# A change to a kernel

A Trainium2 kernel in raw Bass. Each change is traced through the code before it is run; then its result is given, and at the end why.

## The inputs

From the reference program:

~~~python
D_MODEL = 1024
BATCH = 1
SEQ = 512
DEPTH = 2
D_BRANCH = 512
M_HEADS = 4
M_HEAD_DIM = D_BRANCH // M_HEADS
M_CHUNK = 64
M_CONV = 4
R_BLOCKS = 8
R_BLOCK_DIM = D_BRANCH // R_BLOCKS
R_CONV = 4
R_C = 8.0
A_HEADS = 8
A_HEAD_DIM = D_BRANCH // A_HEADS
IDX_HEADS = 8
IDX_DIM = 64
TOPK_MAX = 256
Q_BLOCK = 128
ROPE_THETA = 10000.0
D_FF = 3 * D_MODEL
FFN_CONV = 3
EPS = 1e-6
IN_SPLITS = (
    2 * D_BRANCH,
    D_BRANCH,
    D_BRANCH,
    M_HEADS,
    M_HEADS,
    D_BRANCH,
    D_BRANCH,
    D_BRANCH,
    D_BRANCH,
    D_BRANCH,
    IDX_HEADS * IDX_DIM,
    IDX_DIM,
    IDX_HEADS,
    3 * D_MODEL,
)
N_IN = sum(IN_SPLITS)
CHUNK = 64
D_RWKV = D_MODEL // 2
HEAD_SIZE = 64
N_HEADS = D_RWKV // HEAD_SIZE
D_DECAY_LORA = max(32, int(round(1.8 * D_MODEL ** 0.5 / 32)) * 32)
D_AAA_LORA = max(32, int(round(1.8 * D_MODEL ** 0.5 / 32)) * 32)
D_MV_LORA = max(32, int(round(0.7 * D_MODEL ** 0.5 / 32)) * 32)
D_POOL = D_MODEL // 2
N_MOD = 6 * D_MODEL
def setup_inputs(seed=0):
    out = dict(first_inputs(seed))
    for name, value in second_inputs(seed + 1).items():
        if name != "x":
            out[name + "_2"] = value
    return out
def setup_inputs(seed=0):
    import zlib
    import numpy as np
    out = dict(_drawn_inputs(seed))
    spreads = {}
    factors = {'mlstm_conv_b': 5.5,
     'mlstm_i_bias': 64.0,
     'mlstm_norm': 5.305,
     'rglru_b_a': 44.713,
     'rglru_b_x': 23.775,
     'ffn_conv_b': 3.239,
     'norm_final': 2.729,
     'v_down_2': 2.987,
     'mu_v_2': 7.021,
     'w_up_2': 8.0,
     'a0_2': 8.0,
     'v0_2': 64.0,
     'v_up_2': 2.956,
     'k_k_2': 15.22,
     'k_a_2': 4.192,
     'lnx_g_2': 10.987,
     'lnx_b_2': 60.595,
     'pool_scale_2': 9.388,
     'norm_ffn': 4.118,
     'norm2_g_2': 3.491}
    for name, (base, spread) in spreads.items():
        noise = np.random.default_rng([zlib.crc32(name.encode()), seed]).standard_normal(out[name].shape)
        drawn = base * np.exp(spread * noise) if base else spread * noise
        out[name] = __import__('jax').numpy.asarray(drawn.astype(out[name].dtype))
    for name, factor in factors.items():
        out[name] = (out[name] * factor).astype(out[name].dtype)
    return out
~~~

## The kernel

This version passes the check below. Parts that the changes do not touch are left out, as marked.

~~~python
import math
from collections import namedtuple
from contextlib import ExitStack, contextmanager
import numpy as np
import concourse.bass as bass
from concourse import mybir
FP32 = mybir.dt.float32
FP32R = mybir.dt.float32r
ALU = mybir.AluOpType
ACT = mybir.ActivationFunctionType
AX = mybir.AxisListType
P = 128
D = 1024
S = 512
DEPTH = 2
KD = D // P
# ... lines 17 to 19 left out
SLOT = 256
# ... lines 21 to 31 left out
CH = 64
# ... lines 33 to 38 left out
def constants():
# ... lines 40 to 43 left out
    cols = {}
    cols["ident"] = (p == c)
    cols["ones"] = np.ones((P, P))
# ... lines 47 to 92 left out
        last = [n for n in nums if n + 1 not in nums]
# ... lines 94 to 108 left out
        self.core = core
# ... lines 110 to 177 left out
        after = self.sections[at + len(names):at + len(names) + 1] if more else []
# ... lines 179 to 193 left out
class Kernel:
    SQ, NTMP, RSTD, ROWS = 17, 12, 14, 27
# ... lines 196 to 204 left out
        self.core = core = Core(nc, ctx)
# ... lines 206 to 210 left out
        self.cols = core.sb("param_cols", [P, 2, P])
# ... lines 212 to 218 left out
        self.ps = ctx.enter_context(nc.psum_tensor("banks", [P, 8, S], FP32))
# ... lines 220 to 226 left out
    def c(self, name):
        a, b = CONST_COLS[name]
        return self.const[:, a:b]
# ... lines 230 to 238 left out
    def params(self, bank=5):
        nc, core, ps = self.nc, self.core, self.ps
# ... lines 241 to 270 left out
    def pe_feature(self, pe, u, spent=None, between=None, done=0, order=range(KD), ready=None):
        ring, hi, lo = self.ring, self.hi, self.lo
        for s in (0, 1):
# ... lines 274 to 276 left out
            for t in (0, 1):
# ... lines 278 to 282 left out
                for at, k in enumerate(order):
                    cols = slice(t * P, t * P + P)
# ... lines 285 to 303 left out
    def pe_token(self, pe, u):
        ring, hi, lo = self.ring, self.hi, self.lo
        for s in (0, 1):
# ... lines 307 to 309 left out
            for tt in range(ST):
                if s == 0:
                    pe.wait_ge(ring.bank_free[tt], u)
                rows = slice(tt * P, tt * P + P)
# ... lines 314 to 326 left out
    def sq(self, i):
        return self.arena[:, self.SQ + i % 4, :]
    def square_act(self, act, n, i, m, pairs=True):
# ... lines 330 to 336 left out
        self.nc.scalar.activation(self.sq(slot), self.x[:, m, :], ACT.Square).then_inc(n.squared, 1)
    def six_dve(self, dve, n, j):
        def add(to, other):
            self.nc.vector.tensor_tensor(self.sq(to), self.sq(to), self.sq(other), ALU.add).then_inc(n.pair, 1)
# ... lines 341 to 351 left out
    def sum_columns(self, pe, n, sq, cols, first, last):
# ... lines 353 to 355 left out
        for t in range(ST):
            ins = self.nc.tensor.matmul(self.ps[:, 4 + t, 0:w], sq[:, t * P:t * P + P], cols,
                                        start=first, stop=last)
        return ins
    def sum_slot(self, pe, n, slot, first, last):
        return self.sum_columns(pe, n, self.sq(slot), self.c("ones")[:, 0:1], first, last)
    def spread_pe(self, pe, n, rstd, bank, wait=True):
# ... lines 363 to 415 left out
    def pe_first(self, pe, u, n):
        ring, nc, hi, lo = self.ring, self.nc, self.hi, self.lo
        for s in (0, 1):
# ... lines 419 to 421 left out
            for k in range(KD):
                if s == 0:
                    pe.wait_ge(n.hi, k + 1)
                for t in (0, 1):
                    b, cols = 2 * s + t, slice(t * P, t * P + P)
# ... lines 427 to 432 left out
                for t in (0, 1):
                    b, cols = 2 * s + t, slice(t * P, t * P + P)
# ... lines 435 to 438 left out
    def pe_first_plain(self, pe, u, n, order, sums, spread):
        ring, nc, hi, lo = self.ring, self.nc, self.hi, self.lo
        for s in (0, 1):
# ... lines 442 to 444 left out
            for at, k in enumerate(order):
                if s == 0:
                    pe.wait_ge(n.hi, at + 1)
                for t in (0, 1):
                    b, cols = 2 * s + t, slice(t * P, t * P + P)
# ... lines 450 to 455 left out
                for t in (0, 1):
                    b, cols = 2 * s + t, slice(t * P, t * P + P)
# ... lines 458 to 465 left out
    def pe_first_scaled(self, pe, u, n, order, between, spent):
        ring, nc, hi, lo = self.ring, self.nc, self.hi, self.lo
        for s in (0, 1):
# ... lines 469 to 471 left out
            for at, k in enumerate(order):
                if s == 0:
                    pe.wait_ge(n.hi, at + 1)
                for t in (0, 1):
                    b, cols = 2 * s + t, slice(t * P, t * P + P)
# ... lines 477 to 482 left out
                for t in (0, 1):
                    b, cols = 2 * s + t, slice(t * P, t * P + P)
# ... lines 485 to 492 left out
    def pe_next_normalised(self, pe, u, n, order):
        ring, hi, lo = self.ring, self.hi, self.lo
        for s in (0, 1):
# ... lines 496 to 501 left out
            for at, t in steps:
                b, k, cols = 2 * s + t, order[at], slice(t * P, t * P + P)
# ... lines 504 to 511 left out
    def pe_second_plain(self, pe, u, order, spent):
        ring, hi, lo = self.ring, self.hi, self.lo
        for s in (0, 1):
# ... lines 515 to 520 left out
            for at, t in steps:
                b, k, cols = 2 * s + t, order[at], slice(t * P, t * P + P)
# ... lines 523 to 535 left out
    def merge(self, srcs, gate, acc_at, prod_at, out, first_bank=None, last_gates=None, conditions=None):
        nc, core, ring, ps, A = self.nc, self.core, self.ring, self.ps, self.arena
# ... lines 538 to 568 left out
        def pe_part(pe):
            for b in range(n_br):
# ... lines 571 to 574 left out
                for s in (0, 1):
# ... lines 576 to 578 left out
                    for t in range(4):
# ... lines 580 to 587 left out
                        cols = slice(t * P, t * P + P)
# ... lines 589 to 594 left out
        def dve_part(dve):
            def lo_of(b):
                dve.wait_ge(y_hi, b + 1 - first_made)
                hl = slice(4 * (b % 2), 4 * (b % 2) + 4)
# ... lines 599 to 634 left out
class Outer:
# ... lines 636 to 653 left out
    def at(self, i, s):
        return slice(self.base + 2 * s, self.base + 2 * s + self.width(i))
# ... lines 656 to 662 left out
    def slot_pe(self, pe, i, s, first, left=None):
# ... lines 664 to 669 left out
        for kk in range(width):
            op = self.base + 2 * s + kk
            for m in (self.first_order if first and kk == 0 else range(KD)):
                if first and kk == 0:
                    self.bank_ready(pe, m)
                cols = slice(m * P, m * P + P)
# ... lines 676 to 683 left out
    def last_pe(self, pe, between):
# ... lines 685 to 689 left out
        for n, m in enumerate(self.order):
            cols = slice(m * P, m * P + P)
# ... lines 692 to 703 left out
        last = self.pairs - 1
# ... lines 705 to 750 left out
    def add_dve(self, dve, n):
        k, m = self.k, self.order[n]
        if n == KD - 1:
            dve.wait_ge(k.ring.done[1], self.u0 + self.pairs)
        else:
            dve.wait_ge(self.tile_ok, n + 1)
        x = k.x[:, m, :]
        if n == 0 and self.x_ready is not None:
            self.x_ready(dve)
        if self.gate is None:
            i = k.nc.vector.tensor_tensor(x, x, k.ps[:, m, :], ALU.add)
        else:
            i = k.nc.vector.scalar_tensor_tensor(x, k.ps[:, m, :], self.gate(m), x, ALU.mult, ALU.add)
        i.then_inc(self.n.x, 1)
# ... lines 765 to 768 left out
    def norm(self, gain, shift=None, both=False):
# ... lines 770 to 792 left out
        def dve_part(dve):
            self.dve(dve)
            for i in range(KD):
                self.add_dve(dve, i)
# ... lines 797 to 808 left out
    def plain(self, gain, root_wide, conditions=None, places=range(KD)):
# ... lines 810 to 813 left out
        def sums(pe):
            pe.wait_ge(n.pair, 7)
            for t in range(ST):
                last = k.nc.tensor.matmul(k.ps[:, 4, t:t + 1], k.sq(0)[:, t * P:t * P + P], k.c("ones")[:, 0:1],
# ... lines 818 to 836 left out
        def dve_part(dve):
# ... lines 838 to 850 left out
            for i in range(KD):
                self.add_dve(dve, i)
# ... lines 853 to 869 left out
    def scaled(self, gain, shift, root_wide, column_sums, column_at, shift_sums):
        k, n, last_u, last = self.k, self.n, self.u0 + self.pairs, self.pairs - 1
        nc, ps = k.nc, k.ps
# ... lines 873 to 875 left out
        def sums(pe):
            pe.wait_ge(sums_ok, 2)
            for j in range(4):
                nc.tensor.matmul(ps[:, 4, 4 + j:5 + j], column_sums[:, j * P:j * P + P], k.c("ones")[:, 0:1],
                                 start=True, stop=True)
            pe.wait_ge(n.pair, 7)
            for t in range(ST):
                ins = nc.tensor.matmul(ps[:, 4, t:t + 1], k.sq(0)[:, t * P:t * P + P], k.c("ones")[:, 0:1],
# ... lines 884 to 901 left out
        def dve_part(dve):
# ... lines 903 to 911 left out
            for i in range(KD):
                self.add_dve(dve, i)
# ... lines 914 to 928 left out
    def norm_twice(self, nxt):
        k, n, last_u = self.k, self.n, self.u0 + self.pairs
        ps, nc = k.ps, k.nc
        r1, r12 = (k.token_cols(j) for j in (0, 1))
        roots = k.arena[:, k.RSTD, 0:2 * ST]
        def sums(pe, i):
            pe.wait_ge(n.squared, i + 1)
            k.sum_columns(pe, n, k.sq(i), nxt.sum_cols[:, self.order[i], :], i == 0, i == KD - 1).then_inc(n.summed, 1)
# ... lines 937 to 957 left out
        def dve_part(dve):
            self.dve(dve)
            for i in range(KD):
                self.add_dve(dve, i)
# ... lines 962 to 981 left out
class First(Kernel):
    AQ, AK, AV, QI, KI, SC, YB, T = 0, 4, 8, 12, 16, 17, 21, 25
# ... lines 984 to 1040 left out
    def token_half(self, pe, u, s, between={}):
# ... lines 1042 to 1044 left out
        for tt in range(ST):
            if s == 0:
                pe.wait_ge(ring.bank_free[tt], u)
            rows = slice(tt * P, tt * P + P)
# ... lines 1049 to 1058 left out
    def top_rounds(self, dve, qt, r0, r1):
        A, w, best = self.arena, (qt + 1) * P, self.small[:, 0:8]
        total = A[:, self.SC + qt, 0:w]
        left = A[:, self.SC, S - w:S] if qt < 3 else A[:, self.AV + 2, 0:w]
        for r in range(r0, r1):
            src = total if r == 0 else left
# ... lines 1065 to 1068 left out
        if r1 == TOP_K // 8:
            self.nc.vector.tensor_scalar(total, left, TAKEN / 2, NEG, ALU.is_ge, ALU.mult)
    def branch_inputs(self, n, rope_dram, small_dram, before, after=None, raw=None, late=None):
        nc, core, ring, ps, A = self.nc, self.core, self.ring, self.ps, self.arena
# ... lines 1073 to 1101 left out
        rows_ok, aw_t = sem("gate_rows"), sem("index_weights_t")
# ... lines 1103 to 1116 left out
        cent, sq_ok, var_ok, std_ok, y_ok, yt, yt_used = (sem("centred"), sem("squared"), sem("var"), sem("std"),
# ... lines 1118 to 1168 left out
        def spent_pe(pe):
# ... lines 1170 to 1174 left out
            for k in range(KD):
                for t in (0, 1):
                    cols = slice(t * P, t * P + P)
# ... lines 1178 to 1183 left out
        def aw_pe(pe):
            pe.wait_ge(rows_ok, 2 if late else 1)
# ... lines 1186 to 1189 left out
        def am_pe(pe):
            pe.wait_ge(am_rows, 1)
            for tt in range(ST):
                cols = slice(tt * P, tt * P + P)
# ... lines 1194 to 1197 left out
        def index_pe(pe, qt, hs):
            w = (qt + 1) * P
            for h in hs:
# ... lines 1201 to 1207 left out
                rows = slice(64 * (h % 2), 64 * (h % 2) + 64)
# ... lines 1209 to 1235 left out
        def lru_pe(pe, j):
# ... lines 1237 to 1239 left out
            for q in (0, 1):
                r = slice(64 * q, 64 * q + 64)
# ... lines 1242 to 1356 left out
        def lru_gates_act(act, j):
# ... lines 1358 to 1362 left out
            for m, name in ((0, "lru_ba"), (1, "lru_bx")):
                for q in (0, 1):
                    r = slice(64 * q, 64 * q + 64)
# ... lines 1366 to 1372 left out
        def square_act(act, h):
            act.wait_ge(cent, h + 1)
            nc.scalar.activation(A[:, self.MK + h, :], A[:, self.MQ + h, :], ACT.Square).then_inc(sq_ok, 1)
# ... lines 1376 to 1387 left out
        def act_part(act):
# ... lines 1389 to 1400 left out
            act.drain().then_inc(rows_ok, 1)
# ... lines 1402 to 1513 left out
        def forget_dve(dve):
# ... lines 1515 to 1518 left out
            else:
                dve.wait_ge(rows_ok, 1)
# ... lines 1521 to 1545 left out
        def index_sum(dve, qt, hs):
            w = (qt + 1) * P
            total = A[:, self.SC + qt, 0:w]
            for h in hs:
# ... lines 1550 to 1552 left out
                if h == 0:
                    ts_(total, relu[c % 2][:, 0:w], g, None, ALU.mult).then_inc(relu_used, 1)
                else:
                    stt_(total, relu[c % 2][:, 0:w], g, total, ALU.mult, ALU.add).then_inc(relu_used, 1)
                dve.drain()
            if hs[-1] == A_HEADS - 1:
                diag = total[:, qt * P:qt * P + P]
# ... lines 1560 to 1609 left out
        def var_dve(dve, h):
            v = stat[:, 4 * h:4 * h + 4]
            dve.wait_ge(sq_ok, h + 1)
# ... lines 1613 to 1664 left out
        def dve_part(dve):
# ... lines 1666 to 1679 left out
            if late:
# ... lines 1681 to 1687 left out
                dve.wait_ge(rows_ok, 1)
                tt_(aw_rows, aw_rows, late.root_wide[64:72, :], ALU.mult).then_inc(rows_ok, 1)
# ... lines 1690 to 1807 left out
    def gates_attention(self):
        nc, core, ring, ps, A = self.nc, self.core, self.ring, self.ps, self.arena
# ... lines 1810 to 1817 left out
        total = self.small[:, 66:98]
        SC = 64 ** -0.5
# ... lines 1820 to 1854 left out
        def score_pe(pe, n0, p):
# ... lines 1856 to 1859 left out
            for h in (2 * p, 2 * p + 1):
                r = slice(64 * (h % 2), 64 * (h % 2) + 64)
# ... lines 1862 to 1920 left out
        def att_act(act, n0):
            qt = order[n0]
            n = (qt + 1) * P
            for h in range(A_HEADS):
                c = n0 * A_HEADS + h
                act.wait_ge(negmax, c + 1)
                nc.scalar.activation(prob[c % 2][:, 0:n], prob[c % 2][:, 0:n], ACT.Exp, bias=mx[:, c % 2:c % 2 + 1],
                                     scale=SC, accum_out=total[:, c:c + 1]).then_inc(p_sum, 1)
# ... lines 1929 to 1971 left out
        def att_dve(dve, n0):
# ... lines 1973 to 1992 left out
            tot = total[:, n0 * A_HEADS:(n0 + 1) * A_HEADS]
# ... lines 1994 to 2055 left out
    def ffn_up(self, late, conditions, mod_at, params, down):
# ... lines 2057 to 2061 left out
        nc, core, ring, ps, A = self.nc, self.core, self.ring, self.ps, self.arena
# ... lines 2063 to 2098 left out
        def act_part(act):
# ... lines 2100 to 2116 left out
            def turn(i, more=True):
                if more:
                    act.wait_ge(ada_used, i + 1)
                    conditions.load(act, i)
                for t in (0, 1):
                    self.wait_tile(act, i + u, t)
                    nc.scalar.activation(pad[t][:, 3:3 + S], ps[:, t, :], ACT.Copy)\
                        .then_inc(ring.bank_free[t], 1)
                    act.drain().then_inc(pad_ok, 1)
                self.schedule.hi(act, i + (u + 1), 0)
                gelu(act, i)
            turn(2, False)
            self.schedule.hi(act, u + 3, 1)
            with act.Fori(3, LAST) as i:
                turn(i)
                self.schedule.hi(act, i + (u + 1), 1)
            turn(LAST, False)
# ... lines 2134 to 2228 left out
        down.bank_ready, down.first_order = bank_ready, (0, 1, 6, 7, 2, 3, 4, 5)
# ... lines 2230 to 2247 left out
        self.down = Outer(self, "d_", "down", 6, hidden, cut=True)
# ... lines 2249 to 2278 left out
        down = self.down
# ... lines 2280 to 2286 left out
        down = self.down
# ... lines 2288 to 2293 left out
class Second(Kernel):
# ... lines 2295 to 2298 left out
    KB_TM, V_TM, BB_TM = 40, 32, 44
# ... lines 2300 to 2370 left out
        nc, core, ring, ps, A = self.nc, self.core, self.ring, self.ps, self.arena
# ... lines 2372 to 2534 left out
    def prepare(self, v_first):
        nc, core, ring, ps, A = self.nc, self.core, self.ring, self.ps, self.arena
# ... lines 2537 to 2542 left out
        sq_ok, ss, root, rk_ok, bonus, bv_ok = (sem("key_sq"), sem("key_ss"), sem("key_root"), sem("rk"),
# ... lines 2544 to 2573 left out
        def pe_part(pe):
# ... lines 2575 to 2579 left out
            for j in range(4):
                c = slice(j * P, j * P + P)
# ... lines 2582 to 2595 left out
                pe.wait_ge(sq_ok, j + 1)
# ... lines 2597 to 2656 left out
        def dve_part(dve):
# ... lines 2658 to 2661 left out
            for j in range(4):
# ... lines 2663 to 2666 left out
                tt_(T[2], kk, kk, ALU.mult).then_inc(sq_ok, 1)
# ... lines 2668 to 2710 left out
    def halves(self, h):
        return slice(64 * h, 64 * h + 64)
# ... lines 2713 to 2722 left out
    def scan(self):
        nc, core, ps, A = self.nc, self.core, self.ps, self.arena
# ... lines 2725 to 2748 left out
        cols = lambda cc, pr: slice((cc * NP + pr) * CH, (cc * NP + pr) * CH + CH)
        quarter = lambda pr: slice(pr * CH, pr * CH + CH)
        upper = lambda pr: slice(256 + pr * CH, 256 + pr * CH + CH)
# ... lines 2752 to 2754 left out
        narrow = lambda pr: slice(pr * CH, pr * CH + CH // 2)
        narrow_upper = lambda pr: slice(256 + pr * CH, 256 + pr * CH + CH // 2)
        def pe_part(pe):
            def key_products(g, cc, pr, bank, left):
                tok = slice((2 * g + cc) * CH, (2 * g + cc) * CH + CH)
# ... lines 2760 to 2775 left out
            def output(g, cc, pr):
                tok = slice((2 * g + cc) * CH, (2 * g + cc) * CH + CH)
# ... lines 2778 to 2783 left out
            def right_side(g, cc, pr):
                tok = slice((2 * g + cc) * CH, (2 * g + cc) * CH + CH)
# ... lines 2786 to 2840 left out
            def turn(n):
                src, _, g = TURNS[n]
                pe.wait_ge(tm_used, n + 3)
                self.turn_tokens(src, g, 4 + n % 2).then_inc(tm_turned, 1)
            start_products(0)
            outer_products(0)
            turn(0)
            for g in range(-1, 3):
# ... lines 2849 to 2854 left out
                for n in range(LAST + 1):
# ... lines 2856 to 2862 left out
                    if g < 0:
                        turn((1, 3, 5, 6, 7)[n])
# ... lines 2865 to 2882 left out
                    if g < 0:
                        if n < 2:
                            turn(2 * n + 2)
# ... lines 2886 to 2977 left out
        def dve_part(dve):
# ... lines 2979 to 3024 left out
            def turn(cc):
                nc.vector.transpose(XX[cc][:, 0:256], XX[cc][:, 256:512]).then_inc(xt_ok, 1)
# ... lines 3027 to 3031 left out
            for g in range(-1, 3):
# ... lines 3033 to 3036 left out
                for n in range(LAST):
# ... lines 3038 to 3052 left out
                    for cc in (0, 1):
                        turn(cc)
# ... lines 3055 to 3069 left out
    def mixed(self):
        nc, core, ring, ps, A = self.nc, self.core, self.ring, self.ps, self.arena
        u = self.u0["gates_a"] + 1
        sem = core.sem
        cent, sq_ok, var_ok, root, y_ok, yt, y_out = (sem("centred"), sem("sq_tm"), sem("var"), sem("std"),
# ... lines 3075 to 3077 left out
        sq = self.tiles(self.V_TM, 4).rearrange("p g (u n) -> p (g u) n", n=CH)
# ... lines 3079 to 3101 left out
        def act_part(act):
            act.wait_ge(cent, 1)
            nc.scalar.activation(sq, y, ACT.Square).then_inc(sq_ok, 1)
# ... lines 3105 to 3122 left out
        def dve_part(dve):
# ... lines 3124 to 3130 left out
            dve.wait_ge(sq_ok, 1)
            nc.vector.tensor_reduce(stat, sq, AX.X, ALU.add)
# ... lines 3133 to 3152 left out
    def shift_sums(self, dve, s):
# ... lines 3154 to 3160 left out
        total = self.arena[:, 16, s * SLOT:s * SLOT + SLOT]
        last = nc.vector.tensor_scalar(total, w[:, 0, :], self.shift2(0), None, ALU.mult)
        for k in range(1, KD):
            dve.drain()
            last = nc.vector.scalar_tensor_tensor(total, w[:, k, :], self.shift2(k), total, ALU.mult, ALU.add)
        return last
    def gate_up(self, late, params, down):
        nc, core, ring, ps, A = self.nc, self.core, self.ring, self.ps, self.arena
# ... lines 3169 to 3183 left out
        def act_part(act):
            def turn(i):
                for t in (0, 1):
                    self.wait_tile(act, i + u, t)
                    act.wait_ge(used, i * 2 + (t + 1))
                    nc.scalar.activation(g[t], ps[:, t, :], ACT.Silu).then_inc(silu_ok, 1)
                self.schedule.hi(act, i + (u + 1), 0)
# ... lines 3191 to 3202 left out
            with act.Fori(1, LAST) as i:
                turn(i)
                self.schedule.hi(act, i + (u + 1), 1)
            turn(LAST)
# ... lines 3207 to 3217 left out
                dve.wait_ge(n.hi, KD + at + 1)
                stt_(self.lo[:, order[at], :], normed[at], shift(order[at]), self.hi[:, order[at], :].bitcast(FP32),
                     ALU.add, ALU.subtract).then_inc(n.lo, 1)
            def product(i, t):
                self.wait_tile(dve, i + u, 2 + t)
                dve.wait_ge(silu_ok, i * 2 + (t + 1))
                dst = A[:, bass.ds(i * 2 + (self.HID + t), 1), :].rearrange("p a n -> p (a n)")
                nc.vector.tensor_tensor(dst, ps[:, 2 + t, :], g[t], ALU.mult).then_inc(used, 1)
                dve.sem_inc(ring.bank_free[t], 1)
                dve.drain().then_inc(ring.bank_free[2 + t], 1)
            dve.wait_ge(root_ok, 1)
            normalised(0)
            normalised(1)
            for t in (0, 1):
                self.wait_tile(dve, u, t)
                tt_(g[t], ps[:, t, :], root_wide, ALU.mult).then_inc(rooted_ok, 1)
                dve.drain().then_inc(ring.bank_free[t], 1)
            self.schedule.lo(dve, u + 1, 0)
            for at in range(KD):
                lower(at)
                if at + 2 < KD:
                    normalised(at + 2)
            for t in (0, 1):
                self.wait_tile(dve, u, 2 + t)
                tt_(up[t], ps[:, 2 + t, :], root_wide, ALU.mult).then_inc(ring.bank_free[2 + t], 1)
            self.schedule.lo(dve, u + 1, 1)
            dve.drain()
            for t in (0, 1):
                dve.wait_ge(silu_ok, t + 1)
                stt_(A[:, self.HID + t, :], up[t], column(2 + t), g[t], ALU.add, ALU.mult).then_inc(used, 1)
            with dve.Fori(1, LAST) as i:
                self.schedule.lo(dve, i + (u + 1), 0)
                for t in (0, 1):
                    product(i, t)
                self.schedule.lo(dve, i + (u + 1), 1)
            self.schedule.lo(dve, u + LAST + 1, 0)
            if params:
                params.dve(dve)
            product(LAST, 0)
            for s in (0, 1):
                down.lo(dve, 0, s)
            product(LAST, 1)
            self.schedule.lo(dve, u + LAST + 1, 1)
        def bank_ready(pe, m):
            if m < 4:
                pe.wait_ge(ring.bank_free[m], u + LAST + 1)
            elif m == 5 and params:
                pe.wait_ge(params.cols_ok, 1)
        down.bank_ready = bank_ready
        return Parts(None, pe_part, act_part, dve_part)
    def output(self, down, out):
        nc, core, ps, A = self.nc, self.core, self.ps, self.arena
        sem = core.sem
        x_ok, sq_ok, sq_sum, scaled = sem("f_x"), sem("f_squared"), sem("f_sq_sum"), sem("f_scaled")
        ss_ok, r_ok, rows_ok, left_ok, right_ok, out_done = (sem("f_sum"), sem("f_rstd"), sem("f_rows"), sem("f_left"),
                                                            sem("f_right"), sem("out_done"))
        mean_ok, root_ok = sem("f_mean"), sem("f_root")
        total = A[:, self.RSTD, :]
        rstd = self.small[:, 0:ST]
        y = A[:, 0:8, :].rearrange("p (t k) n -> p t (k n)", t=ST)
        down.order = list(range(KD))
        down.n = down.n._replace(x=x_ok)
        def sp_part(sp):
            for t in range(ST):
                sp.wait_ge(left_ok, t + 1)
                sp.wait_ge(right_ok, t + 1)
                sp.dma_start(out[0, t * P:t * P + P, :], y[:, t, :]).then_inc(out_done, 16)
            sp.wait_ge(out_done, 16 * ST)
        def turn(pe, m, ts):
            for t in ts:
                last = nc.tensor.transpose(ps[:, m // 4 * 4 + t, m % 4 * P:m % 4 * P + P],
                                           self.x[:, m, t * P:t * P + P], self.c("ident"))
            return last
        def pe_part(pe):
            def between(i):
                if i == 5:
                    pe.wait_ge(scaled, 4)
                    turn(pe, 0, range(4))
                    turn(pe, 1, range(4))
                if i == 6:
# ... lines 3298 to 3311 stand in the diff
            last.then_inc(rows_ok, 1)
        def act_part(act):
            down.act(act)
            for m in range(KD):
                act.wait_ge(x_ok, m + 1)
                if m >= 2:
                    act.wait_ge(sq_sum, m - 1)
                nc.scalar.activation(self.sq(m % 2), self.x[:, m, :], ACT.Square).then_inc(sq_ok, 1)
                nc.scalar.activation(self.x[:, m, :], self.x[:, m, :], ACT.Copy, scale=self.col("gain", m))\
                    .then_inc(scaled, 1)
            act.wait_ge(mean_ok, 1)
            nc.scalar.activation(rstd, rstd, ACT.Sqrt).then_inc(root_ok, 1)
            act.wait_ge(r_ok, 1)
            for t in range(ST):
                nc.scalar.activation(y[:, t, 0:512], ps[:, t, :], ACT.Copy, scale=rstd[:, t:t + 1])\
                    .then_inc(left_ok, 1)
        def dve_part(dve):
            down.dve(dve)
            def total_of(m):
                dve.wait_ge(sq_ok, m + 1)
                if m == 0:
                    i = nc.vector.tensor_copy(total, self.sq(0))
                else:
# ... lines 3335 to 3345 stand in the diff
            nc.vector.reciprocal(rstd, rstd)
            dve.drain().then_inc(r_ok, 1)
            for t in range(ST):
                if t == 3:
                    dve.wait_ge(rows_ok, 1)
                nc.vector.tensor_scalar(y[:, t, 512:1024], ps[:, 4 + t, :], rstd[:, t:t + 1], None, ALU.mult)\
                    .then_inc(right_ok, 1)
        return Parts(sp_part, pe_part, act_part, dve_part)
    def front(self, nxt, out_dram=None):
        out = Outer(self, "o_", "w_out", 2, lambda i, s: self.tiles(8 + 4 * i + 2 * s, 2),
                    gate=lambda m: self.mod[:, 16 + m:17 + m])
        mixed = self.mixed()
        merge = self.merge([self.KK, self.R], lambda b, m: self.gate_tile(8 * b + m), 8, 44, out,
                           first_bank=lambda pe, m: pe.wait_ge(self.core.sem("y_affine"), m - 3))
        out.bank_ready = merge.bank_ready
        x_in = self.core.sem("x_in")
        out.x_ready = lambda dve: dve.wait_ge(x_in, 16)
        n1, late = out.scaled(self.gain2, self.shift2, self.arena[:, 15, :], self.arena[:, 16, :], self.small[:, 4:8],
                              self.shift_sums)
        def hidden(i, s):
            if isinstance(i, int) and i == 0:
                return self.tiles(self.HID + s, 1)
            return self.arena[:, bass.ds(i * 4 + (self.HID + 2 * s - 2), 2), :]
        self.down = Outer(self, "e_" if nxt else "last_", "down_first", 6, hidden, first=1, gate=lambda m: self.mod[:, 40 + m:41 + m],
                          cut=nxt is not None)
        params = nxt.params() if nxt else None
        up = self.gate_up(late, params, self.down)
        after = self.down.early() if nxt else self.output(self.down, out_dram)
        def sp_part(sp):
            mixed.sp(sp)
            self.load(sp, ["branch", "branch_a"])
            merge.first_done(sp)
            sp.wait_ge(self.core.sem("x_kept"), 16)
            sp.dma_start(self.x[:, :, :], self.kept_x).then_inc(x_in, 16)
            sp.wait_ge(self.core.sem("branch_lo"), 1)
            sp.dma_start(self.up_copy, self.schedule.section(self.u0["gu"]).src(0, 1)[0][1])\
                .then_inc(self.core.sem("up_copy_in"), 16)
            self.load(sp, ["w_out"])
            if params:
                params.sp(sp)
            self.load(sp, ["gu", "down_first", "down"], more=False)
            if after.sp:
                after.sp(sp)
        def pe_part(pe):
            mixed.pe(pe)
            merge.pe(pe)
            n1.pe(pe)
            up.pe(pe)
            after.pe(pe)
        def act_part(act):
            mixed.act(act)
            merge.act(act)
            n1.act(act)
            up.act(act)
            after.act(act)
        def dve_part(dve):
            mixed.dve(dve)
            if params:
                params.clear(dve)
            merge.dve(dve)
            n1.dve(dve)
            up.dve(dve)
            after.dve(dve)
        return Parts(sp_part, pe_part, act_part, dve_part)
    def back_scan(self, nxt, pool_w, lora_w, v_first):
        down = self.down
        down.settle()
        norm = down.norm(nxt.gain1, nxt.shift1, both=True)
        return joined(Parts(lambda sp: nxt.load_first(sp, "lora"), *norm[1:]),
                      nxt.inputs(down.n, pool_w, lora_w, lambda sp: sp.wait_ge(down.n.lo, KD)),
                      nxt.prepare(v_first), nxt.scan())
def joined(*parts):
    def of(name):
        def part(eng):
            for p in parts:
                if p._asdict()[name] is not None:
                    p._asdict()[name](eng)
        return part
    return Parts(of("sp"), of("pe"), of("act"), of("dve"))
def emit(core, block, *parts, last=False):
    whole = joined(*parts)
    stage, passed = core.stages, core.sem("ring_passed")
    @block.sync
    def _(sp):
        if stage:
            sp.wait_ge(passed, 5 * stage)
        whole.sp(sp)
        if not last:
# ... lines 3434 to 3513 left out
        core = f[0].core
# ... lines 3515 to 3527 left out
    nc, core, ps, A = k.nc, k.core, k.ps, k.arena
# ... lines 3529 to 3531 left out
    ss_ok, mean_ok, root_ok, diag_ok, x_t = (core.sem("x_ss"), core.sem("x_mean"), core.sem("x_root"),
                                             core.sem("x_diag"), core.sem("x_t"))
# ... lines 3534 to 3707 left out
~~~

## The check

Each version is built for the chip and then run in the instruction-level simulator with its race detector on. The run must end, and the outputs must be finite and agree with the reference within bounds. A version can fail by a data race, a semaphore race, a deadlock, NaN or inf, wrong values, a read of memory that it has not written, or a refusal by the build. The simulator fills memory that was never written with NaN and refuses most reads of bytes that still belong to an earlier tile.

## Change 1, to the kernel above

~~~diff
--- before.py
+++ after.py
@@ -3298,14 +3298,19 @@
                     turn(pe, 2, range(4))
                     turn(pe, 3, range(4))
             down.pe(pe, between)
-            for m in range(4, KD):
-                pe.wait_ge(scaled, m + 1 if m > 6 else 7)
-                last = turn(pe, m, range(3))
-            pe.wait_ge(sq_sum, KD)
+            pe.wait_ge(scaled, KD - 1)
+            for m in range(4, KD - 1):
+                turn(pe, m, range(3))
+            pe.wait_ge(sq_sum, KD - 1)
+            pe.wait_ge(sq_ok, KD)
             for t in range(ST):
-                last = nc.tensor.matmul(ps[:, 7, t:t + 1], total[:, t * P:t * P + P], self.c("ones")[:, 0:1],
-                                        start=True, stop=True)
+                cols = slice(t * P, t * P + P)
+                nc.tensor.matmul(ps[:, 7, t:t + 1], total[:, cols], self.c("ones")[:, 0:1], start=True, stop=False)
+                last = nc.tensor.matmul(ps[:, 7, t:t + 1], self.sq((KD - 1) % 2)[:, cols], self.c("ones")[:, 0:1],
+                                        start=False, stop=True)
             last.then_inc(ss_ok, 1)
+            pe.wait_ge(scaled, KD)
+            turn(pe, KD - 1, range(3))
             pe.wait_ge(r_ok, 1)
             for m in range(4, KD):
                 last = turn(pe, m, (3,))
@@ -3335,11 +3340,12 @@
                     dve.drain()
                     i = nc.vector.tensor_tensor(total, total, self.sq(m % 2), ALU.add)
                 i.then_inc(sq_sum, 1)
-            for m in range(KD):
+            for m in range(KD - 1):
                 down.add_dve(dve, m)
                 if m:
                     total_of(m - 1)
-            total_of(KD - 1)
+            total_of(KD - 2)
+            down.add_dve(dve, KD - 1)
             dve.wait_ge(ss_ok, 1)
             nc.vector.tensor_scalar(rstd, ps[:, 7, 0:ST], 1.0 / D, EPS, ALU.mult, ALU.add).then_inc(mean_ok, 1)
             dve.wait_ge(root_ok, 1)
~~~

### Trace

1. The diff, hunk by hunk.
 - Hunk 1a, `pe_part` of `output`: one `pe.wait_ge(scaled, KD - 1)` replaces the per-m waits. Turns of m = 4, 5, 6 for t = 0..2 go to PSUM banks 4, 5, 6. The turn of m = 7 leaves this place.
 - Hunk 1b: the wait on `sq_sum` falls from 8 to 7, and a wait `sq_ok >= 8` is new.
 - Hunk 1c: each column t of bank 7 becomes a two-matmul accumulation, `total` then `self.sq(1)`.
 - Hunk 1d: after `last.then_inc(ss_ok, 1)` come `pe.wait_ge(scaled, KD)` and `turn(pe, KD - 1, range(3))`, which writes banks 4, 5, 6.
 - Hunk 2, `dve_part`: the loop runs m = 0..6, then `total_of(6)`, then `down.add_dve(dve, 7)`. `total_of(7)` is gone.

2. Hunk 1a. Does the turn of m = 4..6 overwrite banks still to be added into x? `turn` writes `ps[:, m // 4 * 4 + t, ...]`, so m = 4, t = 0 is bank 4, columns 0:128; m = 6, t = 2 is bank 6, columns 256:384. Those banks are read by `add_dve` for m = 4, 5, 6. `scaled >= 7` means that ACT's Copy of m = 6 has completed, and ACT passed `act.wait_ge(x_ok, 7)` before it. `x_ok` is raised by `i.then_inc(self.n.x, 1)`, since `down.n` takes `x=x_ok`, so adds 0..6 are complete. Banks 4..6 are free, and x[:, 4..6] hold their scaled values. The wait covers both.

3. Hunk 1b and the DVE loop, run by hand.
 - m = 0: `add_dve(0)`, x_ok = 1.
 - m = 1: `add_dve(1)`, x_ok = 2; `total_of(0)` waits `sq_ok >= 1`, copies sq(0), sq_sum = 1.
 - m = 4: `add_dve(4)`, x_ok = 5; `total_of(3)`, sq_sum = 4.
 - m = 6: `add_dve(6)`, x_ok = 7; `total_of(5)`, sq_sum = 6.
 - Then `total_of(6)` waits `sq_ok >= 7`, adds sq(0), sq_sum = 7.
 - Then `add_dve(7)` waits `ring.done[1]`, x_ok = 8.
 
 ACT at m = 6 needs x_ok 7 and sq_sum 5; at m = 7 it needs x_ok 8 and sq_sum 6. Both values are reached without any step that waits on ACT's m = 7. The PE's `sq_sum >= 7` equals the new final count of 7. No cycle appears in these counts.

4. Is sq(1) right when the PE reads it? `(KD - 1) % 2` is 1, and ACT writes m = 7 into `self.sq(7 % 2)`, the same slot. The previous contents, m = 5, were consumed by `total_of(5)`, and ACT waited `sq_sum >= 6` before overwriting them. `pe.wait_ge(sq_ok, KD)` stands before the read. No printed later write to that slot occurs in `act_part`. The sum is therefore squares 0..6 in `total` plus square 7, all eight of them.

5. Bank 7 before the sums. `add_dve(7)` reads `k.ps[:, 7, :]`. `sq_ok >= 8` follows ACT's `x_ok >= 8`, which follows completion of that add, so the matmuls into `ps[:, 7, t:t + 1]` start after the read.

6. The accumulation. For each t, the first matmul has `start=True` and the next one, into the same column, has `start=False`. The Trainium skill's PSUM page says that a first matmul clears the bits of the whole bank in its quadrants but not the data. The pair for t = 0 is finished before the pair for t = 1 clears bits, so column 0 keeps its value. No two groups are open at once. Operands are SBUF slices of 128 columns with a one-column `ones`, the same form as the replaced matmul.

7. Hunk 1d: who reads banks 4, 5, 6 afterwards, and what orders that reader after the turn of m = 7? The reader is DVE:
 `nc.vector.tensor_scalar(y[:, t, 512:1024], ps[:, 4 + t, :], rstd[:, t:t + 1], ...)`.
 Only t = 3 has a wait: `if t == 3: dve.wait_ge(rows_ok, 1)`. For t = 0, 1, 2 DVE reads all 512 columns of banks 4, 5, 6, including columns 384:512, which only the turn of m = 7 fills.

 The waits DVE passes before t = 0 include `sq_ok` up to 7, those of `add_dve` for m = 0..7, `ss_ok >= 1`, and `root_ok >= 1`.
 - Before the change, the turn of m = 7 was issued before the matmul that raises `ss_ok`. The skill's TensorE page says that matmuls complete in program order, so `ss_ok` then covered that turn.
 - After the change, `ss_ok` is raised by the last sum matmul, and the three transposes follow it behind `pe.wait_ge(scaled, KD)`. An earlier instruction's increment says nothing about a later one.

8. Does another path close it? `root_ok` comes from ACT's Sqrt, which waits `mean_ok`, raised by DVE. ACT has completed Copy 7 in its queue by then or soon after, but that only enables the PE's wait; it does not show that the PE's transposes ran. `r_ok` goes from DVE to PE, the wrong direction. `rows_ok` is raised after the t = 3 turns and would cover m = 7, but DVE waits for it only at t = 3, after the reads for t = 0, 1, 2. Nothing printed orders the PE writes of banks 4..6 before the DVE reads. The accesses are from different engines on the same bytes and banks.

9. How likely is actual overlap? Typically the PE has the whole mean, Sqrt and reciprocal time to do three transposes, so the values may well come out right. The missing order remains, and the check runs the race detector; when a turn is late, DVE would read an old product or collide in the bank.

10. Remaining places. ACT's final reads are banks 0..3, filled by the turns of m = 0..3 inside `between`, which precede the `ss_ok` matmuls on the PE. The t = 3 turns into bank 7 come after `pe.wait_ge(r_ok, 1)`, and DVE's read of `ps[:, 7, 0:ST]` precedes that increment. x[:, 7] for the late turn is guarded by `scaled >= 8`. The `scaled`, `sq_ok` and `sq_sum` counts each show a single incrementing engine in the printed lines.

11. Weighing. The counts, sums and bank 7 all hold. The certain fault is that `turn(pe, KD - 1, range(3))` writes banks 4, 5, 6 after the only semaphore DVE uses to learn those banks are filled. The forecast is a data race between PE's transposes of m = 7 and DVE's `tensor_scalar` reads for t = 0, 1, 2.

Verdict before the run: it fails with a data race (chance of passing: 4 in 100).

### Result

The version failed with a data race.

~~~text
PsumBankConflict: PSUM bank conflict (core 0): DVE READ(banks) and the earlier PE WRITE(banks) both use PSUM bank 4, partitions 0-31, and nothing orders them: the earlier instruction is PE instruction #17772 and engine DVE is only synchronized with PE instructions through #17771.
Prior Instruction I-23829 :  PE Matmult wait:S[x_ss]>=8 out=[dt.float32@banks_set+2432:[[4096, 128], [1, 128]]] in=[dt.float32@consts_set:[[1410, 128], [1, 128]], dt.float32@x_set+3584:[[4096, 128], [1, 128]]] start_tensor_calc=True stop_tensor_calc=True is_transpose=True tile_size=(128, 128) tile_position=(0, 0) 
Current Instruction I-25618 : DVE TensorScalarPtr out=[dt.float32@arena_set+512:[[26640, 128], [1, 512]]] in=[dt.float32@banks_set+2048:[[4096, 128], [1, 512]], dt.float32@small_set:[[300, 128], [1, 1]]] op0=AluOpType.mult reverse0=False op1=AluOpType.bypass reverse1=False apply_transpose=False is_tensor_scalar_addr=False is_scalar_tensor_tensor=False is_tensor_tensor_scan=False negate_second_output=False  update:S[lru_root]++1
~~~

## Trying a fix

Step 7 found it: #17772 is the first transpose of `turn(pe, KD - 1, range(3))`, behind `scaled >= 8` (printed `S[x_ss]>=8`), and #17771 the matmul raising `ss_ok`. DVE's bank 4 read needs a later increment, so that turn should raise `rows_ok`.

~~~diff
--- before.py
+++ after.py
@@ -3311,5 +3311,5 @@
             last.then_inc(ss_ok, 1)
             pe.wait_ge(scaled, KD)
-            turn(pe, KD - 1, range(3))
+            turn(pe, KD - 1, range(3)).then_inc(rows_ok, 1)
             pe.wait_ge(r_ok, 1)
             for m in range(4, KD):
@@ -3353,6 +3353,8 @@
             dve.drain().then_inc(r_ok, 1)
             for t in range(ST):
+                if t == 0:
+                    dve.wait_ge(rows_ok, 1)
                 if t == 3:
-                    dve.wait_ge(rows_ok, 1)
+                    dve.wait_ge(rows_ok, 2)
                 nc.vector.tensor_scalar(y[:, t, 512:1024], ps[:, 4 + t, :], rstd[:, t:t + 1], None, ALU.mult)\
                     .then_inc(right_ok, 1)
~~~

The increment sits on the last of the three transposes, so DVE's wait before t = 0 covers banks 4, 5 and 6. The count of `rows_ok` becomes 2, and the t = 3 wait rises with it; both increments come from PE in order. No cycle appears: the turn needs only ACT's Copy 7, and DVE raises `r_ok` before either wait. A left-out user of `rows_ok` or a hidden second fault is the remaining risk. Chance of passing: 92 in 100.

The patched version passed the check.

The run confirms that the `rows_ok` increment and DVE's wait before t = 0 remove the race without a deadlock, in the simulator; the patched version was not run on a chip. The patch cures the fault and keeps the change whole. It gives up one overlap: DVE's read of bank 4 now waits for the transposes into banks 5 and 6 as well. The two hunks were not tested apart. The printed lines show no other place to mend.

## Why change 1 failed

The deciding rule is the Trainium skill's PSUM page's: two engines must not touch one bank and quadrant at once. Before the change, `ss_ok` came from a matmul issued after the m = 7 turn, and program order on PE let it cover that turn. A chip could collide or read unfilled columns, since nothing in the failing version orders the two accesses (not run).

The trace in hindsight. Step 7 decided it, and step 8 closed the other paths. The message reports only that nothing orders the two accesses, so it leaves the estimate of timing in step 9 open. The patched version's pass bears out the accumulation of step 6 and the counts of step 3, for the simulator only.

To carry over. When work on an engine is moved after the instruction that raises a semaphore, list each engine that used that semaphore to learn the moved work was done, and check that an increment raised by the moved work, or ordered after it, reaches that engine before its first access that conflicts with that work.
